# A change to a kernel

A Trainium2 kernel in raw Bass. Each change is traced through the code before it is run; then its result is given, and at the end why.

## The inputs

From the reference program:

~~~python
D_MODEL = 1024
BATCH = 1
SEQ = 1024
DEPTH = 1
DEC_BATCH = 1
DEC_SEQ = 64
PAST_LEN = 2048
CHUNK = 64
HEAD_DIM = 64
N_HEADS_A = 8
N_IDX_HEADS = 8
IDX_DIM = 64
TOPK_MAX = 256
N_HEADS_B = 8
N_KV_B = 2
GROUP_B = N_HEADS_B // N_KV_B
WINDOW = 128
WINDOW_CHUNKS = WINDOW // CHUNK
NUM_BUCKETS = 32
MAX_DISTANCE = 1024
D_FF = 4 * D_MODEL
EPS = 1e-6
Q_BLOCK = 128
NEG_INF = -1e30
WIDTH_A = N_HEADS_A * HEAD_DIM
WIDTH_B = N_HEADS_B * HEAD_DIM
SPLITS = (WIDTH_A, HEAD_DIM, HEAD_DIM, N_IDX_HEADS * IDX_DIM, IDX_DIM, N_IDX_HEADS,
          WIDTH_B, N_KV_B * HEAD_DIM, N_KV_B * HEAD_DIM, D_MODEL, D_MODEL)
IN_COLS = sum(SPLITS)
kernel_name = 'hybrid_stream_dsa_swa_step'
_drawn_inputs = setup_inputs
def setup_inputs(seed: int = 0) -> dict:
    key = jax.random.key(seed)
    ks = jax.random.split(key, 24)
    f32 = jnp.float32
    def nrm(k, shape, s):
        return jax.random.normal(k, shape, f32) * s
    w_c = min(WINDOW, PAST_LEN)
    return {
        'x_prompt': nrm(ks[0], (BATCH, SEQ, D_MODEL), 1.0),
        'x_sample': nrm(ks[1], (DEC_BATCH, DEC_SEQ, D_MODEL), 1.0),
        'cache_k_a': nrm(ks[2], (DEPTH, DEC_BATCH, PAST_LEN, HEAD_DIM), 1.0),
        'cache_v_a': nrm(ks[3], (DEPTH, DEC_BATCH, PAST_LEN, HEAD_DIM), 1.0),
        'cache_kidx': nrm(ks[4], (DEPTH, DEC_BATCH, PAST_LEN, IDX_DIM), 1.0),
        'cache_k_win': nrm(ks[5], (DEPTH, DEC_BATCH, w_c, N_KV_B, HEAD_DIM), 1.0),
        'cache_v_win': nrm(ks[6], (DEPTH, DEC_BATCH, w_c, N_KV_B, HEAD_DIM), 1.0),
        'c_prompt': nrm(ks[7], (BATCH, D_MODEL), 1.0),
        'c_sample': nrm(ks[8], (DEC_BATCH, D_MODEL), 1.0),
        'w_ada': nrm(ks[9], (DEPTH, D_MODEL, 6 * D_MODEL), 0.5 * D_MODEL ** -0.5),
        'b_ada': nrm(ks[10], (DEPTH, 6 * D_MODEL), 0.02),
        'g_norm1': 1.0 + nrm(ks[11], (DEPTH, D_MODEL), 0.05),
        'w_in': nrm(ks[12], (DEPTH, D_MODEL, IN_COLS), D_MODEL ** -0.5),
        'w_oa': nrm(ks[13], (DEPTH, WIDTH_A, D_MODEL), WIDTH_A ** -0.5),
        'w_ob': nrm(ks[14], (DEPTH, WIDTH_B, D_MODEL), WIDTH_B ** -0.5),
        'w_out': nrm(ks[15], (DEPTH, D_MODEL, D_MODEL), D_MODEL ** -0.5),
        'sinks': nrm(ks[16], (DEPTH, N_HEADS_B), 1.0),
        'rel_table': nrm(ks[17], (NUM_BUCKETS, N_HEADS_A + N_HEADS_B), 0.5),
        'g_norm2': 1.0 + nrm(ks[18], (DEPTH, D_MODEL), 0.05),
        'w_up': nrm(ks[19], (DEPTH, D_MODEL, D_FF), D_MODEL ** -0.5),
        'w_down': nrm(ks[20], (DEPTH, D_FF, D_MODEL), D_FF ** -0.5),
        'g_final': 1.0 + nrm(ks[21], (D_MODEL,), 0.05),
    }
def setup_inputs(seed=0):
    import zlib
    import numpy as np
    out = dict(_drawn_inputs(seed))
    spreads = {}
    factors = {'cache_k_a': 3.769,
     'cache_v_a': 3.176,
     'cache_kidx': 3.468,
     'sinks': 22.651,
     'rel_table': 4.677}
    for name, (base, spread) in spreads.items():
        noise = np.random.default_rng([zlib.crc32(name.encode()), seed]).standard_normal(out[name].shape)
        drawn = base * np.exp(spread * noise) if base else spread * noise
        out[name] = jnp.asarray(drawn.astype(out[name].dtype))
    for name, factor in factors.items():
        out[name] = (out[name] * factor).astype(out[name].dtype)
    return out
~~~

## The kernel

This version passes the check below. Parts that the changes do not touch are left out, as marked.

~~~python
from contextlib import ExitStack, contextmanager
import concourse.bass as bass
from concourse import mybir
F32 = mybir.dt.float32
F32R = mybir.dt.float32r
I32 = mybir.dt.int32
ALU = mybir.AluOpType
ACT = mybir.ActivationFunctionType
AX = mybir.AxisListType.X
P = 128
DM = 1024
SEQ = 1024
DEC = 64
PAST = 2048
CHUNK = 64
HD = 64
TOPK = 256
NBUCKETS = 32
# ... lines 19 to 24 left out
TOK = SEQ + DEC
KT = DM // P
NT = 9
NBLK = SEQ // P
SKEYS = PAST + DEC
GROUPS = [(0, 364), (364, 362), (726, 362)]
ACTW = KT * TOK
REL0 = SKEYS
RELS = SKEYS + P
NBANK = 6
# ... lines 35 to 63 left out
class Count:
    def __init__(self, n=0):
        self.n = n
    def next(self, k=1):
        self.n = self.n + k
        return self.n
# ... lines 70 to 112 left out
def hybrid_step(nc, x_prompt, x_sample, cache_k_a, cache_v_a, cache_kidx, cache_k_win, cache_v_win,
# ... lines 114 to 117 left out
    with ExitStack() as ctx:
# ... lines 119 to 126 left out
        A, B, C = 0, 2 * ACTW, 4 * ACTW
        W = 5 * ACTW
        S = W + 6 * 1024
        w_raw = [at(f"w_raw{s}", [P, 1024], F32, W + 1024 * s) for s in range(2)]
        w_hi = [at(f"w_hi{s}", [P, 1024], F32R, W + 2048 + 1024 * s) for s in range(2)]
        w_lo = [at(f"w_lo{s}", [P, 1024], F32R, W + 4096 + 1024 * s) for s in range(2)]
# ... lines 133 to 140 left out
        ident = keep("ident", [P, P])
        swap_at = small[0]
        swap = keep("swap", [P, P])
        swap_r = keep("swap_r", [P, P], F32R)
        diag_r = keep("diag_r", [P, P], F32R)
        z_out_at = small[0]
        z_out = keep("z_out", [P, 2, TOK])
# ... lines 148 to 154 left out
        row_sq = keep("row_sq", [P, NT])
# ... lines 156 to 182 left out
        x_sq = at("x_sq", [P, DM], F32, B + 13312)
        vec_rows = at("vec_rows", [80, P], F32, B + 14336)
        table_sb = at("table_sb", [NBUCKETS, 16], F32, B + 14464)
        onehot = at("onehot", [NBUCKETS, RELS], F32, B + 14480)
# ... lines 187 to 193 stand in the diff
        kI_lo = at("kI_lo", [P, TOK], F32R, B + 1088)
        kIS_hi = at("kIS_hi", [P, PAST], F32R, B + 2176)
        kIS_lo = at("kIS_lo", [P, PAST], F32R, B + 4224)
        kidx_tok = at("kidx_tok", [P, NT, HD], F32, B + 8512)
        qI_hl = [at(f"qI_hl{s}", [P, 2 * QTOK], F32R, B + 9088 + 2 * QTOK * s) for s in range(2)]
        cacheI = at("cacheI", [P, 16, 2, HD], F32, B + 12416)
        relu_d = [at(f"relu_d{s}", [P, 1024], F32, B + 14464 + 1024 * s) for s in range(2)]
        score = at("score", [P, SEL_W], F32, C)
        selmask = at("selmask", [P, SEL_W], F32R, C)
# ... lines 203 to 266 left out
        psum = ctx.enter_context(nc.psum_tensor("psum", [P, 8, 512], F32))
        psum_w = psum[:, :, :].rearrange("p b c -> p (b c)")
        def bank(b, n=512, rows=slice(0, P)):
            return psum_w[rows, 512 * b:512 * b + n]
        zT = nc.dram_tensor("zT_scratch", (NTILE * P, TOK), F32, kind="Internal")
        xTd = nc.dram_tensor("xT_scratch", (DM, TOK), F32, kind="Internal")
        relF = nc.dram_tensor("rel_bias_scratch", (16, RELS), F32, kind="Internal")
        names = {}
        def sem(name):
            if name not in names:
                names[name] = ctx.enter_context(nc.semaphore(name))
            return names[name]
# ... lines 279 to 315 left out
        for pr in range(4):
            pieces += [(n, 2 * pr, SEL_OFF[b], 0, P * (b + 1)) for n, b in enumerate(SEL_BLOCKS)]
            pieces += [(NSEL - 1, pr, SEL_SAMPLE, c0, min(1024, SKEYS - c0)) for c0 in range(0, SKEYS, 1024)]
            pieces += [(n, 2 * pr + 1, SEL_OFF[b], 0, P * (b + 1)) for n, b in enumerate(SEL_BLOCKS)]
        NPIECE = len(pieces)
        PER_PAIR = NPIECE // 4
        LAST_SAMPLE = max(n for n, p in enumerate(pieces) if p[0] == NSEL - 1)
        last_of = [max(n for n, p in enumerate(pieces) if p[0] == g) for g in range(NSEL)]
# ... lines 324 to 330 stand in the diff
            for g in range(3):
                m = min(m for m in range(PER_PAIR) if steps_done(pr, m) >= KT * (g + 1))
                beside_at.setdefault(PER_PAIR * pr + m + 1, []).append((pr, g))
        def q_groups(n):
            grp = pieces[n][0]
            last = TOK if grp == NSEL - 1 else P * (SEL_BLOCKS[grp] + 1)
            return 3 * (n // PER_PAIR) + next(g + 1 for g, (c0, w) in enumerate(GROUPS) if last <= c0 + w)
# ... lines 338 to 345 stand in the diff
            return bank(6 + (NA + j) % 2, 512, slice(0, 2))[:, 2 * P:3 * P]
        def q_spans(g, odd):
            c0, n = GROUPS[g]
# ... lines 349 to 353 left out
        def sel_cols(n):
            if n < NSEL - 1:
                return slice(SEL_OFF[SEL_BLOCKS[n]], SEL_OFF[SEL_BLOCKS[n]] + P * (SEL_BLOCKS[n] + 1)), slice(0, P)
            return slice(SEL_SAMPLE, SEL_SAMPLE + SKEYS), slice(0, DEC)
        @block.sync
        def _(sp):
            jobs = Count()
            raw_in = sem("raw_in0"), sem("raw_in1")
            def twice(dst, make_src, signal):
# ... lines 363 to 395 stand in the diff
                    sp.dma_start(dst, src).then_inc(raw_in[slot], 16)
            def tiles(slot, k=KT):
                return w_raw[slot][:, :].rearrange("p (k n) -> p k n", k=k)
            def cols(w, width, col, k=KT):
                return bass.AP(w.tensor, col, [[width, P], [P * width, k], [1, 1024 // k]])
# ... lines 401 to 404 left out
                with loop(sp, trips, {jobs: 2}) as i:
                    for u in range(2):
                        load_in(t0, u, i)
# ... lines 408 to 420 stand in the diff
                sp.dma_start(cacheI[:, :, half, :], cache_kidx[0, 0].rearrange("(t p) d -> p t d", p=P))\
                    .then_inc(sem("cacheI_in"), 16)
            load_tile(IDX_TILES[1], 1)
# ... lines 424 to 437 left out
            def load_q(hh):
# ... lines 439 to 441 left out
                twice(lambda r: q_raw[r, :], lambda half: bass.AP(zT, row * TOK, [[TOK, HD], [1, TOK]]), sem("q_in"))
# ... lines 443 to 460 left out
            for slot in range(2):
                sp.wait_ge(sem(f"z_stored{slot}"), 16 * 7)
            twice(lambda r: kA_raw[r, :], lambda half: bass.AP(zT, T_KV * P * TOK, [[TOK, HD], [1, TOK]]), sem("kA_in"))
# ... lines 464 to 473 left out
            for slot in range(2):
                sp.wait_ge(sem(f"z_stored{slot}"), 16 * 15)
# ... lines 476 to 478 left out
            for dst_p, dst_s, tok, c0 in ((k_a_p, k_a_s, kv_tok, 0), (v_a_p, v_a_s, kv_tok, HD)):
                sp.dma_start(rows(dst_p), tok[:, 0:NBLK, c0:c0 + HD]).then_inc(stored, 16)
                sp.dma_start(dst_s[0, 0], tok[0:DEC, NBLK, c0:c0 + HD]).then_inc(stored, 16)
# ... lines 482 to 503 left out
            for half in range(2):
                r = slice(64 * half, 64 * half + 64)
                sp.dma_start(biasBS[r, :, :], bass.AP(relF, (8 + half) * RELS + REL0 - P - (DEC - 1),
                                                      [[1, DEC], [2 * RELS, 4], [1, 3 * CHUNK]])).then_inc(sem("biasBS_in"), 16)
            def load_ada_chunk(j):
                if j >= 2:
                    sp.wait_ge(sem("ada_used"), 4 + j - 1)
# ... lines 511 to 548 left out
            sp.dma_start(xT[:, :, :], bass.AP(xTd, 0, [[TOK, P], [P * TOK, KT], [1, TOK]])).then_inc(sem("xT_in"), 16)
# ... lines 550 to 558 left out
            sp.dma_start(g_fin[:, :], bass.AP(g_final.tensor, 0, [[0, P], [1, DM]])).then_inc(sem("gfin_in"), 16)
            for t in range(NT):
# ... lines 561 to 565 left out
            sp.wait_ge(sem("out_stored"), 16 * 12)
        @block.gpsimd
        def _(pl):
            jobs = Count()
# ... lines 570 to 579 stand in the diff
                pl.tensor_tensor(w_lo[slot][:, :], w_raw[slot][:, :], w_hi[slot][:, :].bitcast(F32),
                                 ALU.subtract).then_inc(sem("w_split"), 1)
            def splits(trips, body, dmas=1):
                per = {jobs: body, hi_made: body, raw_in[0]: 8 * body * dmas, raw_in[1]: 8 * body * dmas}
                with loop(pl, trips, per):
# ... lines 585 to 596 stand in the diff
            splits(8, 2)
            pl.wait_ge(sem("w_split"), 2 + jobs.n)
            for hh in range(16):
                q = q_hl[q_slot(hh)]
                pl.wait_ge(sem("q_hi"), hh + 1)
                pl.tensor_tensor(q[64:P, :], q_raw[64:P, ::-1], q[64:P, :].bitcast(F32), ALU.subtract)\
                    .then_inc(sem("q_split"), 1)
                pl.wait_ge(sem("q_split"), hh + 1)
                if hh % 2 == 1:
                    pair = hh // 2
                    if pair >= 2:
                        pl.wait_ge(sem("piece_made"), through(starts[pair - 1]))
                    for half in range(2):
                        pl.tensor_copy(q_pair[pair_slot(pair)][:, 64 * half:64 * half + 64],
                                       q_hl[q_slot(hh - 1 + half)][:, 0:DEC].bitcast(F32)).then_inc(sem("q_pair_done"), 1)
                    pl.wait_ge(sem("q_pair_done"), hh + 1)
# ... lines 613 to 616 left out
        def _(pe):
            uses = Count()
            jobs = Count()
            def group_product(slot, kt, wk, wc, a_hi, a_lo, ak, c0, n, b, first=False, ready=None):
                whi = w_hi[slot][:, :].rearrange("p (k n) -> p k n", k=kt)
                wlo = w_lo[slot][:, :].rearrange("p (k n) -> p k n", k=kt)
                pe.wait_ge(sem("bank_free"), uses.next())
                for m, (k, a) in enumerate(zip(wk, ak)):
# ... lines 625 to 629 left out
                    if first and m == 0:
                        pe.wait_ge(sem("acc_full"), uses.n)
                        pe.sem_inc(sem("w_used"), 1)
                ins.then_inc(sem("acc_full"), 1)
            def start_job():
                pe.wait_ge(sem("w_split"), 2 + jobs.next())
            per = {jobs: 2, uses: 6}
            def project(trips):
                with loop(pe, trips, dict(per)) as i:
                    for u in range(2):
                        start_job()
                        for g, (c0, n) in enumerate(GROUPS):
# ... lines 642 to 656 stand in the diff
                pe.wait_ge(sem("ada_out"), n)
                for k in range(KT):
# ... lines 659 to 676 stand in the diff
                for m in range(n):
                    ins = pe.transpose(bank(6, 2 * m + 2)[:, 2 * m:2 * m + 2], mod_rows[:, (c0 + m) * P:(c0 + m + 1) * P],
# ... lines 679 to 697 stand in the diff
                                       cacheI[:, 8 * m + k, :, :].rearrange("p a d -> p (a d)"), ident[:, :])
                ins.then_inc(sem("cacheI_turned"), 1)
            def project_tile(u, between=None):
                start_job()
                for g, (c0, n) in enumerate(GROUPS):
                    pe.wait_ge(sem("h_lo_done"), -(-(c0 + n) // P))
# ... lines 704 to 716 stand in the diff
                                   ident[0:HD + 8, 0:HD + 8])
            ins.then_inc(sem("kidx_turned"), 1)
            def beside_step(pr, step):
                g, k = divmod(step, KT)
                c0, m = GROUPS[g]
                slot = pr % 2
                if k == 0 and g == 0:
                    start_job()
                if k == 0:
                    uses.next()
                    pe.wait_ge(sem("bank_free"), uses.n - (1 if pr == 0 and g == 0 else 3) + NBANK)
                    if pr == 3:
                        pe.wait_ge(sem("qI_lo"), 10 + g)
                for p, (w, x) in enumerate(((w_hi, h_hi), (w_hi, h_lo), (w_lo, h_hi))):
                    ins = pe.matmul(bank(4 + g, m), w[slot][:, k * P:k * P + P], x[:, k, c0:c0 + m],
                                    start=(k == 0 and p == 0), stop=(k == KT - 1 and p == 2))
                if k == 0 and g == 0:
                    pe.wait_ge(sem("acc_full"), uses.n)
                    pe.sem_inc(sem("w_used"), 1)
# ... lines 736 to 741 stand in the diff
            for n, (grp, h, _, c0, w) in enumerate(pieces):
                pr, m = divmod(n, PER_PAIR)
                pe.wait_ge(sem("qI_lo"), q_groups(n))
                if n >= 2:
                    pe.wait_ge(sem("relu_done"), n - 1)
                if grp < NSEL - 1:
                    q0 = P * SEL_BLOCKS[grp] - Q0
                    queries = qI_hl[pr % 2][:, (SEQ - Q0) * (h % 2) + q0:(SEQ - Q0) * (h % 2) + q0 + P]
                else:
                    queries = qI_hl[pr % 2][:, 2 * (SEQ - Q0):2 * QTOK]
# ... lines 752 to 766 left out
            pe.wait_ge(sem("bank_free"), uses.n + NBANK)
# ... lines 768 to 797 left out
            pe.wait_ge(sem("bank_free"), uses.n + NBANK)
# ... lines 799 to 878 left out
            def ada_chunk(j):
# ... lines 880 to 883 left out
                ins.then_inc(sem("ada_used"), 1)
# ... lines 885 to 966 left out
            def feed_forward(first):
                for d in range(4):
                    start_job()
                    for g, (c0, n) in enumerate(UP_GROUPS):
                        group_product(d % 2, KT, range(KT), slice(0, P), h2_hi, h2_lo, range(KT), c0, n, 3 * (d % 2) + g,
                                      first=(g == 0), ready=h2_ready if first and d == 0 and g == 0 else None)
                        if first and d == 0 and g == 1:
                            spread_mean()
                for d in range(4):
                    start_job()
                    for q in range(2):
                        for g, (c0, n) in enumerate(GROUPS):
                            if d == 0 and q == 0:
                                pe.wait_ge(sem("u_done"), u_made.n + (10 + g))
                            group_product(d % 2, 4, range(4), slice(q * P, q * P + P), u_hi, u_lo, range(4),
                                          c0, n, 3 * q + g, first=(q == 0 and g == 0))
            feed_forward(True)
            u_made.next(12)
            with loop(pe, 7, {jobs: 8, uses: 36, u_made: 12}):
                feed_forward(False)
            pe.wait_ge(sem("bank_free"), uses.n + NBANK)
            for t in range(NT):
# ... lines 989 to 991 left out
                for k in range(KT):
                    ins = pe.transpose(bank(2 * (t % 4), 1024, slice(0, n))[:, k * P:k * P + P], xT[:, k, t * P:t * P + n], ident[:, :])
                ins.then_inc(sem("fin_turned"), 1)
        @block.scalar
# ... lines 996 to 1012 stand in the diff
                ac.sem_inc(sem(f"z_stored{s}"), (32, 16)[s])
            def ada_out(n, slot):
                ac.wait_ge(sem("ada_used"), n + 1)
                ac.activation(mod_rows[:, bass.ds(n * 512, 512)] if not isinstance(n, int) else mod_rows[:, n * 512:n * 512 + 512],
# ... lines 1017 to 1024 stand in the diff
                ac.wait_ge(sem("x_turned"), t + 1)
                if t >= 2:
# ... lines 1027 to 1040 stand in the diff
            def z_tile(u, before, dst, select=False):
                ac.wait_ge(sem(f"z_stored{u}"), before)
                for g, (c0, n) in enumerate(GROUPS):
                    ac.wait_ge(sem("acc_full"), uses.next() + 1)
                    ac.activation(z_out[:, u, c0:c0 + n], bank(3 * u + g, n), ACT.Copy).then_inc(sem("bank_free"), 1)
                    if select and g != 1:
                        count_signs()
                ac.wait_ge(sem("bank_free"), uses.n + NBANK)
                ac.dma_start(dst, z_out[:, u, :]).then_inc(sem(f"z_stored{u}"), 16)
            def z_evacuate(t0, trips, select=False):
                with loop(ac, trips, {zs: 2, uses: 6, passes: 4 * select}) as i:
                    for u in range(2):
                        z_tile(u, zs.n * 8 + 16,
                               bass.AP(zT, i * (2 * P * TOK) + (t0 + u) * P * TOK, [[TOK, P], [1, TOK]]), select)
            def count_signs():
                ac.wait_ge(sem("thresh_ready"), passes.next())
                for g in range(DVE_SEL, NSEL):
                    c, r = sel_cols(g)
                    ins = ac.activation(sign_dump[g % 2][r, 0:c.stop - c.start], score[r, c], ACT.Sign, scale=-1.0,
                                        bias=thresh[r, g:g + 1].bitcast(F32), accum_out=count[r, g:g + 1])
                ins.then_inc(sem("signs_counted"), 1)
# ... lines 1062 to 1074 stand in the diff
                    r = slice(64 * odd, 64 * odd + 64)
# ... lines 1076 to 1085 stand in the diff
                    q_idx_hi(pr + 1, g, 4 + g)
                    return
                c0, n = GROUPS[g]
                ac.wait_ge(sem("acc_full"), uses.next() + 1)
                ac.activation(z_out[:, 1, c0:c0 + n], bank(4 + g, n), ACT.Copy).then_inc(sem("bank_free"), 1)
            for n, (grp, h, _, c0, w) in enumerate(pieces):
                for pr, g in beside_at.get(n, []):
                    beside_out(pr, g)
# ... lines 1094 to 1097 left out
                if n == LAST_SAMPLE + 2:
                    ac.wait_ge(sem("weighed"), LAST_SAMPLE + 1)
                    ac.activation(half_sum[0:DEC, :], score[DEC:P, SEL_SAMPLE:SEL_W], ACT.Copy).then_inc(sem("half_copied"), 1)
            for pr, g in beside_at.get(NPIECE, []):
                beside_out(pr, g)
            ac.wait_ge(sem("bank_free"), uses.n + NBANK)
            ac.dma_start(bass.AP(zT, T_KV * P * TOK, [[TOK, P], [1, TOK]]), z_out[:, 1, :]).then_inc(sem("z_stored1"), 16)
# ... lines 1105 to 1117 left out
            def q_hi(hh):
# ... lines 1119 to 1122 left out
                ac.activation(q_hl[q_slot(hh)][:, :], q_raw[:, ::-1], ACT.Copy).then_inc(sem("q_hi"), 1)
# ... lines 1124 to 1135 left out
            def copy_turned(g, before, n):
# ... lines 1137 to 1141 left out
                ac.activation(probT[1][:, 0:n], bank(5, n), ACT.Copy).then_inc(sem("turn_read1"), 1)
            def turn_hi(pair, part):
# ... lines 1144 to 1146 left out
                for g, tl in units[starts[pair + 1] - 1]["turn"][part:part + 1]:
                    c0, n = tl[0] * P, min(4 * P, TOK - tl[0] * P)
                    ac.wait_ge(sem(f"turned{g % 2}"), g // 2 + 1)
                    ac.activation(blocks(y_hi[br][:, m, c0:c0 + n], n), forward(bank(4 + g % 2, n), n), ACT.Copy).then_inc(sem("turn_hi"), 1)
# ... lines 1151 to 1183 left out
            with loop(ac, 4, {mixes: 6, gates: 32}) as i:
                for u in range(2):
                    ac.wait_ge(sem(f"gate_in{u}"), gates.n + 32)
                    ac.activation(gate[u][:, :, :], gate[u][:, :, :], ACT.Sigmoid).then_inc(sem("gates_ready"), 1)
                    for g, (c0, n) in enumerate(GROUPS):
                        ac.wait_ge(sem("mix_summed"), mixes.next())
# ... lines 1190 to 1192 left out
            for m in range(KT):
                ac.wait_ge(sem("bank_free"), sums.next(3))
                if m == 0:
                    ac.wait_ge(sem("mod_done"), 2)
                    ac.activation(h2_hi[:, :, 0:2], modT[:, 24:32, :], ACT.Copy).then_inc(sem("h2_hi_done"), 1)
# ... lines 1198 to 1201 left out
                ac.activation(sq_tmp[:, :], xT[:, m, :], ACT.Square).then_inc(sem("squared"), 1)
# ... lines 1203 to 1206 left out
            with loop(ac, 8, {us: 12}):
                for d in range(4):
                    for g, (c0, n) in enumerate(GROUPS):
                        s = (3 * d + g) % 2
                        ac.wait_ge(sem("u_scaled"), us.next())
# ... lines 1212 to 1216 left out
                        ac.activation(u_sq[:, s, 0:n], u_relu[:, s, 0:n], ACT.Square).then_inc(sem("u_squared"), 1)
                        ac.wait_ge(sem("u_squared"), us.n)
                        ac.activation(u_hi[:, d, c0:c0 + n], u_sq[:, s, 0:n], ACT.Copy).then_inc(sem("u_hi_done"), 1)
            def fin_square(t):
                n = P if t < NBLK else DEC
                ac.wait_ge(sem("fin_turned"), t + 1)
                ac.activation(y_sq[t % 2][0:n, :], bank(2 * (t % 4), 1024, slice(0, n)), ACT.Square,
                              accum_out=fin_sq[0:n, t:t + 1]).then_inc(sem("fin_squared"), 1)
# ... lines 1225 to 1232 left out
        def _(dv):
            chain = Count()
            uses = Count()
            def link(ins):
                ins.then_inc(sem("dve_step"), 1)
                dv.wait_ge(sem("dve_step"), chain.next())
            dv.wait_ge(sem("vec_turned"), 1)
            dv.tensor_copy(vecT[:, :], bank(7, 80)).then_inc(sem("vec_done"), 1)
            dv.wait_ge(sem("sig_done"), 1)
            dv.wait_ge(sem("vec_done"), 1)
# ... lines 1243 to 1248 left out
            dv.sem_inc(sem("sink_ready"), 1)
# ... lines 1250 to 1259 left out
            def normalise_x(t):
                n = P if t < NBLK else DEC
                dv.wait_ge(sem("x_squared"), t + 1)
                dv.tensor_scalar(row_sq[0:n, t:t + 1], row_sq[0:n, t:t + 1], 1.0 / DM, EPS, ALU.mult, ALU.add)\
                    .then_inc(sem("x_mean"), 1)
# ... lines 1265 to 1273 stand in the diff
            gain(gain1, 1, 48)
            dv.sem_inc(sem("mod_done"), 1)
            for t in range(NT):
                n = P if t < NBLK else DEC
                s = int(t == NBLK)
                dv.wait_ge(sem("xn_turned"), t + 1)
                if t >= 2:
                    dv.wait_ge(sem("h_lo_done"), t - 1)
                for k in range(KT):
# ... lines 1283 to 1300 stand in the diff
                for odd in range(2):
                    r = slice(64 * odd, 64 * odd + 64)
                    for a, e, o in q_spans(g, odd):
                        ins = dv.tensor_tensor(qI_hl[pair % 2][64 - 64 * odd:P - 64 * odd, o:o + e - a], bank(b, 512, r)[:, a:e],
                                               qI_hl[pair % 2][r, o:o + e - a].bitcast(F32), ALU.subtract)
                ins.then_inc(sem("qI_lo"), 1)
# ... lines 1307 to 1314 stand in the diff
            for odd in range(2):
                dv.tensor_scalar(w_tok[64 * odd:64 * odd + 64, NBLK, 0:4], by_tile[0:DEC, NBLK, HD + odd:HD + 8:2], 8 ** -0.5,
                                 None, ALU.mult)
            dv.tensor_copy(kidx_tok[:, 0:NBLK, :], by_tile[:, 0:NBLK, 0:HD])
# ... lines 1319 to 1324 stand in the diff
                        q_idx_lo(pr + 1, g, 4 + g)
                out = score[:, col + c0:col + c0 + w]
                tile = SEL_BLOCKS[grp] if grp < NSEL - 1 else NBLK
# ... lines 1328 to 1351 left out
            with loop(dv, SEL_BITS, {chain: 5, passes: 1}):
                link(dv.tensor_scalar(cand[:, :], key_bits[:, :], bit[:, 0:1], None, ALU.bitwise_or))
                decode(thresh[:, :], cand[:, :]).then_inc(sem("thresh_ready"), 1)
                dv.wait_ge(sem("thresh_ready"), passes.next())
# ... lines 1356 to 1405 left out
            for m, tok in ((0, kv_tok), (2, vb_tok)):
# ... lines 1407 to 1412 left out
                dv.tensor_copy(tok[0:DEC, NBLK, :], bank(6, P, slice(0, DEC))).then_inc(sem("tok_done"), 1)
# ... lines 1414 to 1424 left out
            def biased(u, between=None):
# ... lines 1426 to 1464 left out
                else:
                    h, pr = u["heads"][0], u["pair"]
# ... lines 1467 to 1543 left out
            dv.sem_inc(sem("mod_done"), 1)
            dv.sem_inc(sem("mixed"), 6)
            uses.n = 3 * 32
            mixes, gates = Count(), Count()
            with loop(dv, 4, {uses: 12, mixes: 6, gates: 2}) as i:
                for u in range(2):
                    dv.wait_ge(sem("gates_ready"), gates.next())
                    for g, (c0, n) in enumerate(GROUPS):
                        s = (3 * u + g) % 2
                        dv.wait_ge(sem("acc_full"), uses.next() + 1)
                        dv.tensor_tensor(mixA[s][:, 0:n], bank(2 * g, n), gate[u][:, 0, c0:c0 + n], ALU.mult)\
                            .then_inc(sem("bank_free"), 1)
                        dv.wait_ge(sem("acc_full"), uses.next() + 1)
                        dv.tensor_tensor(mixB[s][:, 0:n], bank(2 * g + 1, n), gate[u][:, 1, c0:c0 + n], ALU.mult)\
                            .then_inc(sem("bank_free"), 1)
                        dv.wait_ge(sem("bank_free"), uses.n + NBANK)
                        dv.tensor_tensor(mixS[s][:, 0:n], mixA[s][:, 0:n], mixB[s][:, 0:n], ALU.add)\
                            .then_inc(sem("mix_summed"), 1)
                        dv.wait_ge(sem("m_hi_done"), mixes.next())
# ... lines 1563 to 1566 left out
            def add_scaled(m, part, g, b):
# ... lines 1568 to 1576 left out
                ins.then_inc(sem("bank_free"), 1)
            dv.memset(ones[:, :], 1.0).then_inc(sem("ones_ready"), 1)
            dv.memset(sq_sum[:, :], 0.0).then_inc(sem("sq_added"), 1)
            for m in range(KT):
                for g in range(3):
                    dv.wait_ge(sem("acc_full"), uses.next() + 1)
# ... lines 1583 to 1610 left out
            with loop(dv, 8, {uses: 36, relus: 12}):
                for d in range(4):
                    for g, (c0, n) in enumerate(GROUPS):
                        k = 3 * d + g
                        dv.wait_ge(sem("acc_full"), uses.next() + 1)
# ... lines 1616 to 1621 left out
                        dv.sem_inc(sem("bank_free"), 1)
# ... lines 1623 to 1625 left out
                for d in range(4):
                    for q in range(2):
                        for g in range(3):
                            dv.wait_ge(sem("acc_full"), uses.next() + 1)
                            add_scaled(2 * d + q, 5, g, 3 * q + g)
                dv.wait_ge(sem("bank_free"), uses.n + NBANK)
# ... lines 1632 to 1668 left out
~~~

## The check

Each version is built for the chip and then run in the instruction-level simulator with its race detector on. The run must end, and the outputs must be finite and agree with the reference within bounds. A version can fail by a data race, a semaphore race, a deadlock, NaN or inf, wrong values, a read of memory that it has not written, or a refusal by the build. The simulator fills memory that was never written with NaN and refuses most reads of bytes that still belong to an earlier tile.

## Change 1, to the kernel above

~~~diff
--- before.py
+++ after.py
@@ -187,7 +187,7 @@
         bias_rows = at("bias_rows", [16, RELS], F32, A)
         mod_rows = at("mod_rows", [2, 2 * DM], F32, C)
         x_tok = [at(f"x_tok{s}", [P, DM], F32, x_at) for s, x_at in
-                 enumerate((C + 6144, C + 7168, B + 8192, B + 9216, z_out_at, z_out_at + 1024))]
+                 enumerate((C + 6144, C + 7168, B + 8192, B + 9216, z_out_at, z_out_at + 1024, C + 2048, C + 3072, C + 4096))]
         h_hi = at("h_hi", [P, KT, TOK], F32R, A)
         h_lo = at("h_lo", [P, KT, TOK], F32R, A + ACTW)
         kI_hi = at("kI_hi", [P, TOK], F32R, B)
@@ -324,7 +324,7 @@
         def last_same(n):
             return max((m for m in range(n) if pieces[m][0] == pieces[n][0] and pieces[m][3] == pieces[n][3]), default=None)
         def steps_done(pr, m):
-            first = 4 if pr == 0 else 0
+            first = KT if pr == 0 else 0
             return min(3 * KT, first + (3 * KT - first) * (m + 1) // PER_PAIR)
         beside_at = {}
         for pr in range(4):
@@ -338,8 +338,9 @@
         def seq_spans(g):
             c0, n = GROUPS[g]
             return [(c0, n, 0)] if c0 + n <= SEQ else [(c0, SEQ - c0, 0), (SEQ, c0 + n - SEQ, 1)]
-        XRING = len(x_tok)
-        AHEAD = 4
+        REL_BANKS = [2, 3, 4, 5, 7]
+        XTURNS = [[0], [1, 2], [3, 4, 5], [6, 7, 8]]
+        IDX_BANKS = {(0, 0): 6, (1, 0): 7, (0, 1): 0, (1, 1): 1, (0, 2): 4, (1, 2): 5}
         IDX_TILES = [T_QI + 1, T_QI + 2, T_QI + 3, T_KV]
         NADA = 4 * DM // P
         def ada_out_at(j):
@@ -363,33 +364,31 @@
                 for half in range(2):
                     sp.dma_start(dst(slice(64 * half, 64 * half + 64)), make_src(half)).then_inc(signal, 16)
             sp.dma_start(ident[:, :], ident_in).then_inc(sem("ident_in"), 16)
-            sp.dma_start(swap[:, :], swap_in).then_inc(sem("swap_in"), 16)
+            for src, r0, n in ((c_prompt, 64, 8), (c_sample, 72, 8), (b_ada, 0, 48), (g_norm1, 48, 8), (g_norm2, 56, 8)):
+                sp.dma_start(vec_rows[r0:r0 + n, :], bass.AP(src.tensor, 0, [[P, n], [1, P]])).then_inc(sem("vec_in"), 16)
             sp.dma_start(onehot[:, :], onehot_in).then_inc(sem("table_in"), 16)
             sp.dma_start(table_sb[:, :], rel_table).then_inc(sem("table_in"), 16)
-            for src, r0, n in ((b_ada, 0, 48), (g_norm1, 48, 8), (g_norm2, 56, 8), (c_prompt, 64, 8), (c_sample, 72, 8)):
-                sp.dma_start(vec_rows[r0:r0 + n, :], bass.AP(src.tensor, 0, [[P, n], [1, P]])).then_inc(sem("vec_in"), 16)
+            sp.dma_start(swap[:, :], swap_in).then_inc(sem("swap_in"), 16)
             sp.dma_start(sink_b[:, :], bass.AP(sinks.tensor, 0, [[0, P], [1, 8]])).then_inc(sem("sink_in"), 16)
             def load_ada(n, slot):
                 sp.dma_start(ada_w[slot][:, :, :],
                              bass.AP(w_ada.tensor, n * 512, [[6 * DM, P], [P * 6 * DM, KT], [1, 512]]))\
                     .then_inc(sem(f"ada_in{slot}"), 16)
             def load_x(t):
-                if t >= XRING:
-                    sp.wait_ge(sem("xn_turned"), t - XRING + 1)
                 src = x_prompt[0, t * P:t * P + P, :] if t < NBLK else x_sample[0, :, :]
-                sp.dma_start(x_tok[t % XRING][0:(P if t < NBLK else DEC), :], src).then_inc(sem(f"x_in{t % XRING}"), 16)
+                sp.dma_start(x_tok[t][0:(P if t < NBLK else DEC), :], src).then_inc(sem(f"x_in{t}"), 16)
             def store_xT(t):
                 n = P if t < NBLK else DEC
                 sp.wait_ge(sem("xT_staged"), t + 1)
                 sp.dma_start(bass.AP(xTd, t * P, [[TOK, P], [P * TOK, KT], [1, n]]),
                              xT_out[t % 2][:, :, 0:n]).then_inc(sem(f"xT_stored{t % 2}"), 16)
-            for n in range(4):
-                load_x(n)
-                if n >= 2:
-                    sp.wait_ge(sem("ada_used"), n - 1)
-                load_ada(n, n % 2)
-                if n >= 2:
-                    store_xT(n - 2)
+            load_x(0)
+            load_ada(0, 0)
+            for t in range(1, 5):
+                load_x(t)
+            load_ada(1, 1)
+            for t in range(5, NT):
+                load_x(t)
             def load_w(slot, srcs):
                 sp.wait_ge(sem("w_split"), jobs.next())
                 for dst, src in srcs:
@@ -408,13 +407,14 @@
             def load_tile(t, slot):
                 load_in(t - slot, slot)
             load_tile(T_KI, 0)
-            for t in range(4, XRING):
-                load_x(t)
             load_tile(T_QI, 1)
-            for t in range(2, NT):
+            for n in range(2, 4):
+                store_xT(2 * n - 4)
+                store_xT(2 * n - 3)
+                sp.wait_ge(sem("ada_used"), n - 1)
+                load_ada(n, n % 2)
+            for t in range(4, NT):
                 store_xT(t)
-                if XRING <= t + 4 < NT:
-                    load_x(t + 4)
             load_tile(IDX_TILES[0], 0)
             sp.wait_ge(sem("h_lo_done"), NT)
             for half in range(2):
@@ -570,10 +570,11 @@
             raw_in = [Count(), Count()]
             hi_made = Count()
             pl.sem_inc(sem("w_split"), 2)
-            def split(slot, dmas=1):
+            def split(slot, dmas=1, fresh=False):
                 j = jobs.next()
                 pl.wait_ge(sem(f"raw_in{slot}"), raw_in[slot].next(16 * dmas))
-                pl.wait_ge(sem("w_used"), j)
+                if not fresh:
+                    pl.wait_ge(sem("w_used"), j)
                 pl.sem_inc(sem("split_begun"), 1)
                 pl.tensor_copy(w_hi[slot][:, :], w_raw[slot][:, :]).then_inc(sem("w_hi_made"), 1)
                 pl.wait_ge(sem("w_hi_made"), hi_made.next())
@@ -585,12 +586,14 @@
                     for u in range(body):
                         split(u % 2, dmas)
             split(0)
+            split(1, fresh=True)
+            pl.wait_ge(sem("w_split"), 4)
             for t in range(NT):
                 n = P if t < NBLK else DEC
                 pl.wait_ge(sem("h_hi_done"), t + 1)
                 pl.tensor_tensor(h_lo[:, :, t * P:t * P + n], h_f[t % 2][:, :, 0:n],
                                  h_hi[:, :, t * P:t * P + n].bitcast(F32), ALU.subtract).then_inc(sem("h_lo_done"), 1)
-            for n in range(1, 6):
+            for n in range(2, 6):
                 split(n % 2)
             splits(2, 2)
             splits(3, 2)
@@ -642,15 +645,17 @@
                             group_product(u, KT, range(KT), slice(0, P), h_hi, h_lo, range(KT), c0, n, 3 * u + g, first=(g == 0))
             pe.sem_inc(sem("w_used"), 1)
             pe.sem_inc(sem("acc_full"), 1)
-            pe.wait_ge(sem("table_in"), 32)
-            n_rel = RELS // 5
-            for m in range(5):
-                ins = pe.matmul(bank(m, n_rel, slice(0, 16)), table_sb[:, :], onehot[:, n_rel * m:n_rel * (m + 1)],
-                                start=True, stop=True)
-            ins.then_inc(sem("rel_made"), 1)
             pe.wait_ge(sem("ident_in"), 16)
             pe.wait_ge(sem("vec_in"), 16 * 5)
             pe.transpose(bank(7, 80), vec_rows[:, :], ident[0:80, 0:80]).then_inc(sem("vec_turned"), 1)
+            pe.wait_ge(sem("table_in"), 32)
+            n_rel = RELS // 5
+            for m, b in enumerate(REL_BANKS):
+                if b == 7:
+                    pe.wait_ge(sem("vec_done"), 1)
+                ins = pe.matmul(bank(b, n_rel, slice(0, 16)), table_sb[:, :], onehot[:, n_rel * m:n_rel * (m + 1)],
+                                start=True, stop=True)
+            ins.then_inc(sem("rel_made"), 1)
             pe.wait_ge(sem("silu_done"), 1)
             def ada(n, in_count, slot):
                 pe.wait_ge(sem(f"ada_in{slot}"), in_count)
@@ -659,18 +664,19 @@
                     ins = pe.matmul(bank(6 + slot, 512, slice(0, 2)), siluT[:, k::KT], ada_w[slot][:, k, :],
                                     start=(k == 0), stop=(k == KT - 1))
                 ins.then_inc(sem("ada_used"), 1)
-            pe.wait_ge(sem("rel_copied"), 1)
             def turn_x(t):
                 n = P if t < NBLK else DEC
-                pe.wait_ge(sem(f"x_in{t % XRING}"), 16 * (t // XRING + 1))
+                pe.wait_ge(sem(f"x_in{t}"), 16)
                 if t >= 1:
                     pe.wait_ge(sem("xT_staged"), t)
                 for k in range(KT):
-                    ins = pe.transpose(bank(0, 1024)[:, k * P:k * P + n], x_tok[t % XRING][0:n, k * P:k * P + P],
-                                       ident[0:n, 0:n])
+                    ins = pe.transpose(bank(0, 1024)[:, k * P:k * P + n], x_tok[t][0:n, k * P:k * P + P], ident[0:n, 0:n])
                 ins.then_inc(sem("x_turned"), 1)
-            for n in range(AHEAD):
-                turn_x(n)
+            for n, turns in enumerate(XTURNS):
+                for t in turns:
+                    turn_x(t)
+                if n == 1:
+                    pe.wait_ge(sem("rel_copied"), 1)
                 ada(n, 16 * (n // 2 + 1), n % 2)
             def turn_mod(c0, n, out_count):
                 pe.wait_ge(sem("ada_out"), out_count)
@@ -679,19 +685,44 @@
                                        ident[0:2, 0:2])
                 ins.then_inc(sem("mod_turned"), 1)
             turn_mod(0, 16, 1 + 4)
-            for t in range(NT):
+            def turn_normed(t):
                 n = P if t < NBLK else DEC
                 pe.wait_ge(sem("x_normed"), t + 1)
                 if t >= 2:
                     pe.wait_ge(sem("h_f_done"), t - 1)
                 for k in range(KT):
-                    ins = pe.transpose(bank(2 + 2 * (t % 2), 1024)[:, k * P:k * P + n],
-                                       x_tok[t % XRING][0:n, k * P:k * P + P], ident[0:n, 0:n])
+                    ins = pe.transpose(bank(2 + 2 * (t % 2), 1024)[:, k * P:k * P + n], x_tok[t][0:n, k * P:k * P + P],
+                                       ident[0:n, 0:n])
                 ins.then_inc(sem("xn_turned"), 1)
-                if t + AHEAD < NT:
-                    turn_x(t + AHEAD)
+            def index_steps(u, g, ks):
+                c0, n = GROUPS[g]
+                for k in ks:
+                    if k == 0:
+                        if g == 0:
+                            start_job()
+                        pe.wait_ge(sem("bank_free"), uses.next())
+                        pe.wait_ge(sem("h_lo_done"), -(-(c0 + n) // P))
+                    for p, (w, x) in enumerate(((w_hi, h_hi), (w_hi, h_lo), (w_lo, h_hi))):
+                        ins = pe.matmul(bank(IDX_BANKS[u, g], n), w[u][:, k * P:k * P + P], x[:, k, c0:c0 + n],
+                                        start=(k == 0 and p == 0), stop=(k == KT - 1 and p == 2))
+                    if k == 0 and (u, g) in ((0, 0), (1, 2)):
+                        pe.wait_ge(sem("acc_full"), uses.n)
+                        pe.sem_inc(sem("w_used"), 1)
+                if k == KT - 1:
+                    ins.then_inc(sem("acc_full"), 1)
+            for t in range(6):
+                turn_normed(t)
             pe.wait_ge(sem("xT_staged"), NT)
             pe.wait_ge(sem("mod_done"), 1)
+            index_steps(0, 0, range(4))
+            turn_normed(6)
+            index_steps(0, 0, range(4, KT))
+            turn_normed(7)
+            index_steps(1, 0, range(KT))
+            turn_normed(8)
+            for g in (1, 2):
+                for u in range(2):
+                    index_steps(u, g, range(KT))
             def turn_cache(m):
                 for k in range(8):
                     ins = pe.transpose(bank(6, 1024)[:, k * P:k * P + P],
@@ -704,13 +735,9 @@
                     group_product(u, KT, range(KT), slice(0, P), h_hi, h_lo, range(KT), c0, n, 3 * u + g, first=(g == 0))
                     if between:
                         between(g)
-            project_tile(0)
             pe.wait_ge(sem("cacheI_in"), 32)
             turn_cache(0)
-            project_tile(1)
-            pe.wait_ge(sem("kIS_lo_done"), 1)
-            turn_cache(1)
-            pe.wait_ge(sem("bank_free"), NBANK + 3)
+            pe.wait_ge(sem("bank_free"), NBANK + 5)
             for t in range(NT):
                 n = P if t < NBLK else DEC
                 ins = pe.transpose(bank(0, 1152, slice(0, n))[:, t * P:t * P + HD + 8], z_out[0:HD + 8, 0, t * P:t * P + n],
@@ -736,6 +763,10 @@
                 if k == KT - 1:
                     ins.then_inc(sem("acc_full"), 1)
             for step in range(4):
+                beside_step(0, step)
+            pe.wait_ge(sem("kIS_lo_done"), 1)
+            turn_cache(1)
+            for step in range(4, KT):
                 beside_step(0, step)
             pe.wait_ge(sem("kIS_lo_done"), 2)
             pe.wait_ge(sem("w_tok_done"), 1)
@@ -996,17 +1027,17 @@
         def _(ac):
             zs = Count()
             uses = Count()
-            ac.wait_ge(sem("rel_made"), 1)
-            for m in range(5):
-                n = RELS // 5
-                ins = ac.activation(bias_rows[:, n * m:n * m + n], bank(m, n, slice(0, 16)), ACT.Copy)
-            ins.then_inc(sem("rel_copied"), 1)
-            ac.wait_ge(sem("rel_copied"), 1)
-            ac.dma_start(relF.ap(), bias_rows[:, :]).then_inc(sem("rel_stored"), 16)
             ac.wait_ge(sem("vec_done"), 1)
             ac.activation(sig_c[:, :], vecT[:, 64:80], ACT.Sigmoid).then_inc(sem("sig_done"), 1)
             ac.wait_ge(sem("swap_in"), 16)
             ac.activation(swap_r[:, :], swap[:, :], ACT.Copy, scale=-NEG_R).then_inc(sem("swap_r_done"), 1)
+            ac.wait_ge(sem("rel_made"), 1)
+            for m, b in enumerate(REL_BANKS):
+                n = RELS // 5
+                ins = ac.activation(bias_rows[:, n * m:n * m + n], bank(b, n, slice(0, 16)), ACT.Copy)
+            ins.then_inc(sem("rel_copied"), 1)
+            ac.wait_ge(sem("rel_copied"), 1)
+            ac.dma_start(relF.ap(), bias_rows[:, :]).then_inc(sem("rel_stored"), 16)
             ac.sem_inc(sem("ada_out"), 1)
             ac.sem_inc(sem("bank_free"), NBANK)
             for s in range(2):
@@ -1017,8 +1048,8 @@
                               bank(6 + slot, 512, slice(0, 2)), ACT.Copy).then_inc(sem("ada_out"), 1)
             def x_stats(t):
                 n = P if t < NBLK else DEC
-                ac.wait_ge(sem(f"x_in{t % XRING}"), 16 * (t // XRING + 1))
-                ac.activation(x_sq[0:n, :], x_tok[t % XRING][0:n, :], ACT.Square, accum_out=row_sq[0:n, t:t + 1])\
+                ac.wait_ge(sem(f"x_in{t}"), 16)
+                ac.activation(x_sq[0:n, :], x_tok[t][0:n, :], ACT.Square, accum_out=row_sq[0:n, t:t + 1])\
                     .then_inc(sem("x_squared"), 1)
                 ac.wait_ge(sem("x_mean"), t + 1)
                 ac.activation(row_rstd[0:n, t:t + 1], row_sq[0:n, t:t + 1], ACT.Sqrt).then_inc(sem("x_root"), 1)
@@ -1027,14 +1058,13 @@
                     ac.wait_ge(sem(f"xT_stored{t % 2}"), 16 * (t // 2))
                 ac.activation(xT_out[t % 2][:, :, 0:n], bank(0, 1024).rearrange("p (k c) -> p k c", k=KT)[:, :, 0:n],
                               ACT.Copy).then_inc(sem("xT_staged"), 1)
-            for n in range(AHEAD):
-                x_stats(n)
+            for n, turns in enumerate(XTURNS):
+                for t in turns:
+                    x_stats(t)
                 ada_out(n, n % 2)
             ac.wait_ge(sem("rel_stored"), 16)
-            for t in range(NT):
+            def h_high(t):
                 n = P if t < NBLK else DEC
-                if t + AHEAD < NT:
-                    x_stats(t + AHEAD)
                 ac.wait_ge(sem("h_f_done"), t + 1)
                 ac.activation(h_hi[:, :, t * P:t * P + n], h_f[t % 2][:, :, 0:n], ACT.Copy).then_inc(sem("h_hi_done"), 1)
             passes = Count()
@@ -1062,13 +1092,6 @@
             def keys_hi(dst, src, read, value, signal):
                 ac.wait_ge(sem(read), value)
                 ac.activation(dst, src, ACT.Copy, scale=HD ** -0.5).then_inc(sem(signal), 1)
-            for g, (c0, n) in enumerate(GROUPS):
-                c = slice(c0, c0 + n)
-                ac.wait_ge(sem("acc_full"), uses.next() + 1)
-                ac.activation(kI_hi[0:64, c], bank(g, n, slice(0, 64)), ACT.Copy, scale=HD ** -0.5)
-                ac.activation(kI_hi[64:P, c], bank(g, n, slice(0, 64)), ACT.Copy, scale=HD ** -0.5)
-                ac.activation(z_out[0:HD + 8, 0, c], bank(g, n, slice(0, HD + 8)), ACT.Copy).then_inc(sem("kI_hi_done"), 1)
-            keys_hi(kIS_hi[:, 0:1024], bank(6, 1024), "cacheI_turned", 1, "kIS_hi_done")
             def q_idx_hi(pair, g, b):
                 ac.wait_ge(sem("acc_full"), uses.next() + 1)
                 for odd in range(2):
@@ -1076,10 +1099,25 @@
                     for a, e, o in q_spans(g, odd):
                         ins = ac.activation(qI_hl[pair % 2][r, o:o + e - a], bank(b, 512, r)[:, a:e], ACT.Copy)
                 ins.then_inc(sem("qI_hi"), 1)
+            def k_idx_hi(g, b):
+                c0, n = GROUPS[g]
+                c = slice(c0, c0 + n)
+                ac.wait_ge(sem("acc_full"), uses.next() + 1)
+                ac.activation(kI_hi[0:64, c], bank(b, n, slice(0, 64)), ACT.Copy, scale=HD ** -0.5)
+                ac.activation(kI_hi[64:P, c], bank(b, n, slice(0, 64)), ACT.Copy, scale=HD ** -0.5)
+                ac.activation(z_out[0:HD + 8, 0, c], bank(b, n, slice(0, HD + 8)), ACT.Copy).then_inc(sem("kI_hi_done"), 1)
+            for t in range(7):
+                h_high(t)
             ac.wait_ge(sem("xT_stored0"), 16 * 5)
             ac.wait_ge(sem("xT_stored1"), 16 * 4)
-            for g in range(3):
-                q_idx_hi(0, g, 3 + g)
+            k_idx_hi(0, IDX_BANKS[0, 0])
+            h_high(7)
+            q_idx_hi(0, 0, IDX_BANKS[1, 0])
+            h_high(8)
+            for g in (1, 2):
+                k_idx_hi(g, IDX_BANKS[0, g])
+                q_idx_hi(0, g, IDX_BANKS[1, g])
+            keys_hi(kIS_hi[:, 0:1024], bank(6, 1024), "cacheI_turned", 1, "kIS_hi_done")
             keys_hi(kIS_hi[:, 1024:2048], bank(6, 1024), "cacheI_turned", 2, "kIS_hi_done")
             def beside_out(pr, g):
                 if pr < 3:
@@ -1265,9 +1303,9 @@
                 dv.wait_ge(sem("x_root"), t + 1)
                 link(dv.reciprocal(row_rstd[0:n, t:t + 1], row_rstd[0:n, t:t + 1]))
                 dv.wait_ge(sem("x_turned"), t + 1)
-                x = x_tok[t % XRING][0:n, :]
+                x = x_tok[t][0:n, :]
                 dv.tensor_scalar(x, x, row_rstd[0:n, t:t + 1], None, ALU.mult).then_inc(sem("x_normed"), 1)
-            for t in range(AHEAD):
+            for t in range(NT):
                 normalise_x(t)
             dv.wait_ge(sem("mod_turned"), 1)
             mod_out(0, 16, [bank(6, 32)[:, s::2] for s in range(2)])
@@ -1283,18 +1321,16 @@
                     ins = dv.tensor_scalar(h_f[t % 2][:, k, 0:n], bank(2 + 2 * (t % 2), 1024)[:, k * P:k * P + n],
                                            gain1[:, k, s:s + 1], modT[:, k, s:s + 1], ALU.mult, ALU.add)
                 ins.then_inc(sem("h_f_done"), 1)
-                if t + AHEAD < NT:
-                    normalise_x(t + AHEAD)
             def keys_lo(dst, src, hi, made, value, signal):
                 dv.wait_ge(sem(made), value)
                 dv.scalar_tensor_tensor(dst, src, HD ** -0.5, hi.bitcast(F32), ALU.mult, ALU.subtract).then_inc(sem(signal), 1)
-            for g, (c0, n) in enumerate(GROUPS):
-                c, key = slice(c0, c0 + n), bank(g, n, slice(0, 64))
+            def k_idx_lo(g, b):
+                c0, n = GROUPS[g]
+                c, key = slice(c0, c0 + n), bank(b, n, slice(0, 64))
                 dv.wait_ge(sem("kI_hi_done"), g + 1)
                 dv.scalar_tensor_tensor(kI_lo[64:P, c], key, HD ** -0.5, kI_hi[0:64, c].bitcast(F32), ALU.mult, ALU.subtract)
                 dv.scalar_tensor_tensor(kI_lo[0:64, c], key, HD ** -0.5, kI_hi[0:64, c].bitcast(F32), ALU.mult, ALU.subtract)\
                     .then_inc(sem("bank_free"), 1)
-            keys_lo(kIS_lo[:, 0:1024], bank(6, 1024), kIS_hi[:, 0:1024], "kIS_hi_done", 1, "kIS_lo_done")
             qs = Count()
             def q_idx_lo(pair, g, b):
                 dv.wait_ge(sem("qI_hi"), qs.next())
@@ -1307,8 +1343,9 @@
                 dv.wait_ge(sem("qI_lo"), qs.n)
                 dv.sem_inc(sem("bank_free"), 1)
             for g in range(3):
-                q_idx_lo(0, g, 3 + g)
-            keys_lo(kIS_lo[:, 1024:2048], bank(6, 1024), kIS_hi[:, 1024:2048], "kIS_hi_done", 2, "kIS_lo_done")
+                k_idx_lo(g, IDX_BANKS[0, g])
+                q_idx_lo(0, g, IDX_BANKS[1, g])
+            keys_lo(kIS_lo[:, 0:1024], bank(6, 1024), kIS_hi[:, 0:1024], "kIS_hi_done", 1, "kIS_lo_done")
             dv.wait_ge(sem("kidx_turned"), 1)
             by_tile = bank(0, 1152).rearrange("p (t c) -> p t c", t=NT)
             dv.tensor_scalar(w_tok[:, 0:NBLK, :], by_tile[:, 0:NBLK, HD:HD + 8], 8 ** -0.5, None, ALU.mult)
@@ -1319,6 +1356,7 @@
             dv.tensor_copy(kidx_tok[0:DEC, NBLK, :], by_tile[0:DEC, NBLK, 0:HD]).then_inc(sem("w_tok_done"), 1)
             dv.wait_ge(sem("w_tok_done"), 1)
             dv.sem_inc(sem("kidx_done"), 1)
+            keys_lo(kIS_lo[:, 1024:2048], bank(6, 1024), kIS_hi[:, 1024:2048], "kIS_hi_done", 2, "kIS_lo_done")
             for n, (grp, h, col, c0, w) in enumerate(pieces):
                 for pr, g in beside_at.get(n, []):
                     if pr < 3:
~~~

### Trace

1. The hunks in the diff's order.
   - `x_tok` grows from six buffers to nine: C+2048, C+3072 and C+4096 are new.
   - `steps_done` starts pair 0 at KT steps instead of 4.
   - Constants: `REL_BANKS`, `XTURNS` and `IDX_BANKS` replace `XRING` and `AHEAD`.
   - sync: `vec_in` loads move earlier, x loads lose their ring wait, and ada loads 2 and 3 move behind `load_tile(T_KI, 0)` and `load_tile(T_QI, 1)`.
   - gpsimd: `split(1, fresh=True)` runs before the `h_lo` loop, with a wait `w_split` >= 4.
   - tensor: vec transpose before rel products, rel banks 2,3,4,5,7, x turns grouped by `XTURNS`, index projection through `index_steps`, `turn_cache` reordered.
   - scalar: rel copy after sigmoid, `h_high`, `k_idx_hi` and `q_idx_hi` interleaved.
   - vector: all `normalise_x` first, `k_idx_lo`/`q_idx_lo` interleaved, second `keys_lo` moved after `kidx_done`.

2. Space for the new `x_tok`. `mod_rows` is [2, 2*DM] at C, so columns C..C+2047. New tiles cover C+2048..C+5119, and old ones C+6144..C+8191. ACTW is 8*1088 = 8704, so all lie in C..C+8703. Residents such as `ada_w`, `xT_out` and `h_f` sit in lines left out. `score` at C starts after the index products. A clash with an unseen tile cannot be settled; C+5120..6143 remains unclaimed by this list, which suggests a chosen gap.

3. Do x buffers at `z_out_at` outlive themselves? x_tok[4] and [5] occupy `z_out` columns 0..2047 of 2176. `k_idx_hi(0)` writes `z_out[0:72, 0, 0:364]`, which is x_tok[4]. Its last reader is `turn_normed(4)`. The writer waits `acc_full` for the first index group, which the tensor queue issues after `turn_normed(5)`, and matmuls complete in program order. Closed for 4. For z_out[:,0,726:1088], columns up to 1087 touch x_tok[5] (1024..), also read earlier. Closed.

4. kI tiles in B. `kI_hi` is B..B+1087, `kI_lo` B+1088..2175, `kIS_hi` B+2176..4223, `qI_hl` from B+9088. x_tok[2] and [3] occupy B+8192..10239, last read by `turn_normed(3)`; `q_idx_hi(0,0)` writes after `acc_full`, later. `xT_out` probably lies in B: scalar waits `xT_stored0` 80 and `xT_stored1` 64 before `k_idx_hi(0)`, so it is covered even at the earlier place.
   `h_f` is the further question. `k_idx_hi(0)` writes B..B+363 while h_f for tiles 7 and 8 is still being written, and `q_idx_hi(0,0)` writes `qI_hl[0]`. In the old order all h_f work ended first. The tile h_f is declared in lines left out. x_sq (B+13312..14335) is read by no one later. `cacheI` at B+12416..14463 is loaded after `h_lo_done` NT, hence after x_sq. The printed lines do not place h_f.

5. w_split and w_used. `pl.sem_inc(w_split, 2)`; split(0) gives 3, split(1) gives 4. `load_w` waits `w_split` >= 1, then 2, then 3 for IDX_TILES[0] into slot 0. `split(0)` has j=1 and waits `w_used` >= 1, met by the initial increment. The fresh split(1), j=2, reads raw slot 1 and writes w_hi[1]/w_lo[1], never read earlier; safe. `split(2%2)` has j=3 and waits `w_used` >= 3. Increments: initial 1, then in `index_steps` at (0,0) and at (1,2), giving 2 and 3.
   Meaning: for job 3 (slot 0) w_used 3 must imply the slot-0 products ended. The second increment is at (1,2), k=0, after (0,2) on the in-order queue. At that moment `acc_full` >= uses.n is required: the sixth use has uses.n = 6, and acc_full's initial 1 plus five ended products gives 6. That includes (0,2). So slot 0 is finished. Job 4 (slot 1) waits `w_used` 4, which comes from beside_step pair 0, k=0,g=0, waiting `acc_full` >= 7, all six ended. Closed.

6. `start_job` in `index_steps`: `w_split` >= 2+1 = 3 for u=0, 4 for u=1. Then beside pair 0 waits 5: job 3, slot 0. Matching pr % 2 = 0. Good.

7. `bank_free` on the tensor side: initial 6; waits are uses.next() = 1..6, all met at once by the initial six. Banks: 6, 7, 0, 1, 4, 5. Are those free of earlier readers? Bank 6 last: `turn_mod` in bank 6, read by vector before `mod_done` 1, waited. ada(2) also there, before. Bank 7: ada(3), read by ada_out, and `turn_mod` waited `ada_out` 5. Bank 0/1: turn_x(8) read by scalar xT_staged (waited NT) and perhaps by others; normalise_x reads x_tok, not these banks. Banks 4,5: turn_normed odd t; last t=7, read by vector `h_f_done` 8. Product (0,2) waits `h_lo_done` >= ceil(1088/128)=9, which needs h_hi_done 9 and h_f_done 9. Closed. Banks 2,3 hold t=6 and 8 and are not index banks.

8. h_lo waits: (0,0) n=364: ceil(364/128)=3; `turn_normed(6)` is queued after four k-steps. (u,1): 726/128 → 6. h_lo for tile 0 requires `w_split` 4, that is T_QI loaded. Sync issues T_QI before anything it waits for on h. Does sync block earlier? store_xT(0) follows T_QI. Scalar x_stats(2) waits `xT_stored0` >= 16: store_xT(0) in n=2 iteration. Iteration n=2: store 0, store 1, wait `ada_used` 1, load ada 2; n=3: stores 2, 3, wait `ada_used` 2, load ada 3. Tensor order: x0, ada0, x1, x2, rel wait, ada1, x3,x4,x5, ada2, x6..8, ada3. store_xT(3) needs xT_staged 4, from x3, before ada2. ada2's load needs store 0/1 and ada_used 1: met. x4 staged needs xT_stored0 >= 32 (stores 0,2): store 2 issued in n=3 before the wait for ada_used 2. x5 needs store 3. ada2 needs load 2, issued. x6 needs store 4: loop t=4. No cycle.

9. Scalar: x_stats(t) then ada_out(n) with `ada_used` n+1. Vector: normalise_x(t) needs x_turned; x_stats waits x_mean from vector. Before those, vector runs its printed vec and sig steps and more in unseen lines; on scalar the printed sigmoid comes first. REL: bank 7 product waits `vec_done` 1, from vector's copy; scalar's rel copy then. turn_x(0) uses banks 0,1 and ada0 bank 6, disjoint from rel. ada1 uses bank 7 after `rel_copied`. turn_normed's banks 2..5 are later still. Scalar moving rel copy after swap: swap load is on sync early, no wait. `bias_rows` at A must be stored before h_hi: `rel_stored` wait precedes h_high. Its DMA reads A while nothing else writes. `onehot` at B+14480 is read by rel products; relu_d later.

10. Deadlock around the interleave. Vector h loop: t waits xn_turned t+1. h_f[t%2] reuse: waits h_lo_done t-1. Tile 6 on vector needs turn_normed(6), issued after (0,0) k 0..3, needing h_lo_done 3: fine. turn_normed(7) follows k 4..7. Scalar: h_high 0..6, then k_idx_hi(0) waits acc_full 2 from (0,0) end: needs only h_lo 3. Then h_high(7), q_idx_hi(0,0), h_high(8). (1,0) precedes turn_normed(8). Vector reaches k_idx_lo only after h_f 8. No cycle. `xT_stored` waits: stores 0..8, sync does not wait on scalar further. x_normed: vector normalises all nine, needing x_turned 9, before mod_out; tensor does them before `turn_mod`. Fine. Vector's `mod_turned` 1 needs ada_out 5; fine.

11. Order of uses: tensor (0,0),(1,0),(0,1),(1,1),(0,2),(1,2). Scalar's acc_full next()+1 gives 2..7 in the same order: k0,q0,k1,q1,k2,q2. Vector bank_free increments k0→7, q0→8, k1→9, q1→10, k2→11, q2→12.

12. `turn_cache(0)` writes bank(6,1024), banks 6 and 7, with only `cacheI_in` waited. (0,0) in bank 6 and (1,0) in bank 7 were read by scalar and vector: k0 and q0 readers. What orders them? Tensor has not waited `bank_free` above 6 by then: the index waits were 1..6. Its other waits after `turn_normed(8)`: `h_lo_done` 9, `acc_full` 6, `cacheI_in` 32. `cacheI_in` follows sync's `h_lo_done` NT, which follows h_high(8), which follows scalar's reads of k0 and q0 on its strict FIFO queue (issue order). But vector's k_idx_lo(0) and q_idx_lo(0,0) read banks 6 and 7 after h_f 8, ordered by nothing before `cacheI_turned`. `bank_free` >= 11 comes after `turn_cache(0)`. Sync's intermediate wait before cacheI is `load_tile(IDX_TILES[0])` → `w_split` 3, unrelated, and `h_lo_done`. cacheI's own destination overlaps x_sq only.

13. Does something else close it? (1,2)'s `acc_full` wait orders tensor against itself. Vector reads of bank 6 come after `kI_hi_done` 1 and then immediately after the h_f loop, while the tensor engine still runs four products of 24 matmuls each before `turn_cache(0)`. In time the reads will have finished, yet no semaphore records it; a race detector judges by order.
    Does `pe.wait_ge(bank_free, uses.next())` reach 7? uses starts at 0 (the passing version's NBANK + 3 = 9 after six uses implies three freed, confirming the base); six uses give 6.
    The former code reached bank 6 with no index product there.

14. Remaining: kidx transposes in banks 0-2 wait `bank_free` 11, covering k1 (bank 0), q1 (bank 1) and k2. beside pair 0 waits uses.n-1+6 = 7-1+6 = 12, for bank 4; fine. turn_cache(1) waits `kIS_lo_done` 1; vector's second keys_lo sits after `kidx_done`, while tensor's first eight beside steps lie ahead; no cycle.

15. Weighing: weights, the ring and the deadlock paths close. The open one is `turn_cache(0)` writing banks 6 and 7 against vector's `k_idx_lo(0, 6)` and `q_idx_lo(0, 0, 7)`. The Trainium skill's PSUM page says engines must be semaphore-guarded by bank. The forecast is a race between these accesses, present on any schedule since no chain of waits joins them.

Verdict before the run: it fails with a data race (chance of passing: 12 in 100).

### Result

The version failed with a data race.

~~~text
PsumBankConflict: PSUM bank conflict (core 0): PE WRITE(psum) and the earlier DVE READ(psum) both use PSUM bank 6, partitions 0-31, and nothing orders them: the earlier instruction is DVE instruction #113 and engine PE is only synchronized with DVE instructions through #111.
Prior Instruction I-9329 : DVE TensorScalarPtr out=[dt.float32r@kI_lo_116_set:[[1088, 64], [1, 364]]] in=[dt.float32@psum_set+3072:[[4096, 64], [1, 364]], 0.125, dt.float32@kI_hi_115_set:[[1088, 64], [1, 364]]] op0=AluOpType.mult reverse0=False op1=AluOpType.subtract reverse1=False apply_transpose=False is_tensor_scalar_addr=False is_scalar_tensor_tensor=True is_tensor_tensor_scan=False negate_second_output=False  update:S[bank_free]++1
Current Instruction I-1552 :  PE Matmult wait:S[cacheI_in]>=32 out=[dt.float32@psum_set+3072:[[4096, 128], [1, 128]]] in=[dt.float32@ident_55_set:[[128, 128], [1, 128]], dt.float32@cacheI_122_set:[[2048, 128], [1, 128]]] start_tensor_calc=True stop_tensor_calc=True is_transpose=True tile_size=(128, 128) tile_position=(0, 0) 
~~~

## Trying a fix

Step 12 found this: `I-1552` is the first transpose of `turn_cache(0)`, waiting only `cacheI_in` >= 32; `I-9329` is the `k_idx_lo(0, 6)` read that raises `bank_free` to 7. Bank 7 needs `q_idx_lo(0, 0, 7)`, count 8, so a wait for `NBANK + 2` covers both.

~~~diff
--- before.py
+++ after.py
@@ -737,4 +737,5 @@
                         between(g)
             pe.wait_ge(sem("cacheI_in"), 32)
+            pe.wait_ge(sem("bank_free"), NBANK + 2)
             turn_cache(0)
             pe.wait_ge(sem("bank_free"), NBANK + 5)
~~~

Count 8 follows both vector reads of banks 6 and 7, which themselves follow the scalar reads through `kI_hi_done` and `qI_hi`. Vector needs `turn_normed(8)` and the first two index groups, all queued on tensor before this wait, so no cycle forms. `turn_cache(1)` already waits `kIS_lo_done` 1. The risk left is a second fault in the later beside steps, which the first run never reached. Chance of passing: 77 in 100.

The patched version passed the check.

The pass confirms that ordering tensor behind vector's reads in `k_idx_lo(0, 6)` and `q_idx_lo(0, 0, 7)` cures the fault; the patched version was not run on a chip. The message names bank 6 only; that bank 7 needs the same order is read from the code. The try's "both vector reads" are these two helpers, not two instructions: `k_idx_lo(0, 6)` alone reads bank 6 with two. Nothing of the change is undone. What goes is the overlap of `turn_cache(0)` with those reads, with slightly more order than needed: its first four transposes write bank 6 alone, for which count 7 would do. The second call needs no mending, since it waits `kIS_lo_done` 1.

## Why change 1 failed

The rule, from the Trainium skill's PSUM page, is that two engines' accesses to one bank and quadrant must be ordered. Before the change the index products used banks `3 * u + g`, 0 to 5; `mod_done` covered the reads of bank 6 and `ada_out` those of bank 7. On silicon an actual overlap would raise `PSUM_COLLISION`; whether the timing allows one was not tried.

The trace in hindsight. The forecast was right, by the right cause: steps 12 and 13 decided it.
Step 12 is false in "cacheI's own destination overlaps x_sq only": cacheI spans B+12416 to B+14463, so it also covers `vec_rows` at B+14336 to B+14463; that tile is transposed long before.
Step 14 is false in "tensor's first eight beside steps lie ahead": four steps, `range(4)`, precede `turn_cache(1)`; steps 4 to 7 follow it.
Step 4 says too much in "In the old order all h_f work ended first": scalar's wait for `h_f_done` 9 had ended vector's writes of h_f, but nothing made it wait for gpsimd's `h_lo` subtractions of the last two tiles, which read h_f; the first index group waited only for `h_lo_done` 3.
Step 13 asserts without support that "In time the reads will have finished": no wait makes it so, and no timing was measured.
Steps 2 and 4 left h_f and other unprinted placements open. The patched version keeps them and passes, so the simulator found no clash there, nor in the reordered waits of steps 5 to 11.

To carry over. When a change moves products into PSUM banks that a later instruction also writes, check that a chain of waits orders that write after the last read of the same bank and quadrant by every other engine; here a wait for `bank_free` 8 does it for vector's reads. A wait that the initial count already meets does not order the write after any of those reads.
